# A change to a kernel

A Trainium2 kernel in raw Bass. Each change is traced through the code before it is run; then its result is given, and at the end why.

## The inputs

From the reference program:

~~~python
D_MODEL = 1024
BATCH = 1
SEQ = 1024
DEPTH = 1
CTX_LEN = 256
GRID_W = 64
MIX_WIDTH = D_MODEL
POOL_WIDTH = MIX_WIDTH // 2
POOL_GROUPS = 4
POOL_GROUP_W = POOL_WIDTH // POOL_GROUPS
POOL_WINDOWS = (2, 4, 8, 16)
GLA_WIDTH = MIX_WIDTH - POOL_WIDTH
GLA_HEADS = 4
GLA_DV = GLA_WIDTH // GLA_HEADS
GLA_DK = GLA_DV // 2
GLA_QK = GLA_HEADS * GLA_DK
GATE_RANK = 16
GATE_NORM = 16.0
CHUNK = 32
N_EXPERTS = 16
N_GROUPS = 4
EXPERTS_PER_GROUP = N_EXPERTS // N_GROUPS
TOP_K = 2
D_EXPERT = D_MODEL // 2
MOE_BLOCK = 128
N_MOD = 6
EPS = 1e-6
IN_SPLITS = (POOL_WIDTH, POOL_WIDTH + GLA_QK, POOL_WIDTH + 2 * GLA_QK,
             POOL_WIDTH + 2 * GLA_QK + GLA_WIDTH, POOL_WIDTH + 2 * GLA_QK + 2 * GLA_WIDTH)
IN_WIDTH = IN_SPLITS[-1] + 2 * GATE_RANK
kernel_name = "hybrid_pool_gla_moe_prefix_dit"
_drawn_inputs = setup_inputs
def setup_inputs(seed: int = 0) -> dict:
    key = jax.random.key(seed)
    ks = jax.random.split(key, 22)
    nrm = lambda kk, shape, scale: scale * jax.random.normal(kk, shape, jnp.float32)
    return {
        "x": nrm(ks[0], (BATCH, SEQ, D_MODEL), 1.0),
        "c": nrm(ks[1], (BATCH, D_MODEL), 1.0),
        "ctx": nrm(ks[2], (BATCH, CTX_LEN, D_MODEL), 1.0),
        "c_ctx": nrm(ks[3], (D_MODEL,), 1.0),
        "w_mod": nrm(ks[4], (DEPTH, D_MODEL, N_MOD * D_MODEL), 0.5 * D_MODEL ** -0.5),
        "b_mod": nrm(ks[5], (DEPTH, N_MOD * D_MODEL), 0.02),
        "norm1": 1.0 + nrm(ks[6], (DEPTH, D_MODEL), 0.05),
        "norm2": 1.0 + nrm(ks[7], (DEPTH, D_MODEL), 0.05),
        "w_in": nrm(ks[8], (DEPTH, D_MODEL, IN_WIDTH), D_MODEL ** -0.5),
        "w_gk2": nrm(ks[9], (DEPTH, 2, GATE_RANK, GLA_QK), GATE_RANK ** -0.5),
        "b_gk": nrm(ks[10], (DEPTH, 2, GLA_QK), 0.5),
        "w_pool": nrm(ks[11], (DEPTH, POOL_GROUPS, POOL_GROUP_W, POOL_GROUP_W), POOL_GROUP_W ** -0.5),
        "pool_scale": 1.0 + nrm(ks[12], (DEPTH, POOL_WIDTH), 0.1),
        "gla_gain": 1.0 + nrm(ks[13], (DEPTH, GLA_DV), 0.05),
        "w_out": nrm(ks[14], (DEPTH, MIX_WIDTH, D_MODEL), MIX_WIDTH ** -0.5),
        "w_router": nrm(ks[15], (D_MODEL, N_EXPERTS), D_MODEL ** -0.5),
        "router_bias": nrm(ks[16], (N_EXPERTS,), 0.01),
        "w1": nrm(ks[17], (DEPTH, N_EXPERTS, D_MODEL, D_EXPERT), D_MODEL ** -0.5),
        "w3": nrm(ks[18], (DEPTH, N_EXPERTS, D_MODEL, D_EXPERT), D_MODEL ** -0.5),
        "w2": nrm(ks[19], (DEPTH, N_EXPERTS, D_EXPERT, D_MODEL), D_EXPERT ** -0.5),
        "norm_f": 1.0 + nrm(ks[20], (D_MODEL,), 0.05),
    }
def setup_inputs(seed=0):
    import zlib
    import numpy as np
    out = dict(_drawn_inputs(seed))
    spreads = {}
    factors = {'ctx': 4.025, 'c_ctx': 4.714, 'gla_gain': 3.256}
    for name, (base, spread) in spreads.items():
        noise = np.random.default_rng([zlib.crc32(name.encode()), seed]).standard_normal(out[name].shape)
        drawn = base * np.exp(spread * noise) if base else spread * noise
        out[name] = __import__('jax').numpy.asarray(drawn.astype(out[name].dtype))
    for name, factor in factors.items():
        out[name] = (out[name] * factor).astype(out[name].dtype)
    return out
~~~

## The kernel

This version passes the check below. Parts that the changes do not touch are left out, as marked.

~~~python
from contextlib import ExitStack
import numpy as np
import concourse.bass as bass
from concourse import mybir
F32 = mybir.dt.float32
I32 = mybir.dt.int32
F32R = mybir.dt.float32r
ALU = mybir.AluOpType
ACT = mybir.ActivationFunctionType
AX = mybir.AxisListType
P = 128
D = 1024
KC = D // P
NX = 8
NCT = 2
NT = NX + NCT
N_MOD = 6
EPS = 1e-6
GRID_W = 64
GRID_H = NX * P // GRID_W
WINDOWS = (2, 4, 8, 16)
NG = len(WINDOWS)
HALF = 512
HEADS = 4
DV = 128
DK = 64
QK = HEADS * DK
# ... lines 28 to 37 stand in the diff
MAXB = 31
NB = MAXB + 1
UNIT = KC * HALF
BIG = 1.0e30
def box_inverse_counts():
    out = np.zeros((NG, GRID_H + GRID_W), np.float32)
    for g, w in enumerate(WINDOWS):
# ... lines 45 to 49 left out
def hybrid_block(nc, x, c, ctx_in, c_ctx, w_mod, b_mod, norm1, norm2, w_in, w_gk2, b_gk, w_pool,
                 pool_scale, gla_gain, w_out, w_router, router_bias, w1, w3, w2, norm_f, inv_counts, out):
    with ExitStack() as stack:
        def sb(name, shape, dt=F32):
            return stack.enter_context(nc.sbuf_tensor(name, shape, dt))
        def sem(name):
            return stack.enter_context(nc.semaphore(name))
        ARENA = 49152
        with nc.sbuf_tensor("arena", [P, ARENA], F32) as arena:
            pass
        def at(off, pattern=None, n=None, **dims):
            v = arena[:, off:off + n]
            return v.rearrange(pattern, **dims) if pattern else v
        O_HX = 2 * UNIT
        O_S = O_HX + KC * NT * P
        PART = KC * HC
        O_T = PART
        with nc.sbuf_tensor("low_even", [P, PART], F32R) as low_even, nc.sbuf_tensor("hx_h", [P, NT, KC, P], F32R) as hx_h, \
                nc.sbuf_tensor("hx_l", [P, NT, KC, P], F32R) as hx_l, nc.sbuf_tensor("low_odd", [P, PART], F32R) as low_odd, nc.sbuf_tensor("high", [P, PART], F32R) as high_part:
            pass
        hx = [hx_h, hx_l]
        O_L = O_T + NT * D
        O_ODD = O_T + NT * 2 * D
        raw_part = [at(0, None, PART), at(O_ODD, None, PART)]
        low_part = [low_even, low_odd]
        early_mod = [at(O_T + 4 * D + j * UNIT, "p (k n) -> p k n", UNIT, k=KC) for j in range(4)]
        out_w = [at(h * UNIT, "p (k n) -> p k n", UNIT, k=KC) for h in range(2)]
        with nc.sbuf_tensor("lead_l", [P, O_L], F32), nc.sbuf_tensor("hx_f", [P, NT, KC, P], F32) as hx_f:
            pass
        hx_full = [hx_f[:, t] for t in range(NT)]
        free_h, free_l = O_T + NX * D, O_L + NX * D
        state_in = [at((free_h, free_l)[t // 4] + (t % 4) * HALF, "p (d a n) -> p d a n", HALF, d=2, a=2) for t in range(NX)]
        O_F = O_S + NX * HALF
        O_Q = O_F + 4096
        qdec = at(O_Q, "p (t d a i) -> p t d a i", NX * HALF, t=NX, d=2, a=2)
        O_K = O_Q + NX * HALF
        kdec = at(O_K, "p (t d a i) -> p t d a i", NT * HALF, t=NT, d=2, a=2)
        O_V = O_K + NT * HALF
        vals = at(O_V, "p (t n) -> p t n", NT * HALF, t=NT)
        O_G = O_V + NT * HALF
# ... lines 90 to 104 stand in the diff
        w_gk = at(O_U + 2304, "p (d n) -> p d n", 2 * QK, d=2)[0:33]
        rT = at(O_U + 2816, None, NT * P)[0:33]
        boxa = at(free_h, "p (r w) -> p r w", 2048, r=32)
        boxb = at(free_l, "p (r w) -> p r w", 2048, r=32)
        smask = at(O_K + NX * HALF, "p (h d n) -> p h d n", 1024, h=2, d=2)
        ssum = at(O_V + NX * HALF, "p (h n) -> p h n", HALF, h=2)
        onorm = at(O_V + NX * HALF + HALF, None, HALF)
        x2 = at(O_L, "p (t n) -> p t n", NX * D, t=NX)
        g1b, a2b = (at(O_HX + i * D, None, D) for i in range(2))
        assert O_L == O_HX + UNIT
        s2b = at(O_F, None, D)
        hx2 = at(O_F + D, "p (s n) -> p s n", 2 * D, s=2)
        hx2T = at(O_F + 3 * D, None, D)
        cmpb = at(O_G, "p (b e) -> p b e", NB * NE, b=NB)
        slotw = at(O_G + D + 2 * NX * P + 2 * NX * NB, "p (s b) -> p s b", 2 * NX * NB, s=2 * NX)
        with nc.sbuf_tensor("lead_columns", [P, O_G + D], F32), \
                nc.sbuf_tensor("onehot", [P, 2 * NX, P], F32R) as onehot, nc.sbuf_tensor("slotv", [P, 2 * NX, NB], F32R) as slotv:
            pass
        PLACES = 4
        raw = sb("raw", [P, PLACES * UNIT])
        sb("gain_columns", [P, D])
        xTh = sb("xTh", [P, D], F32R)
# ... lines 127 to 132 left out
        xTl = sb("xTl", [P, D], F32R)
        hTh = sb("hTh", [P, HALF], F32R)
        hTl = sb("hTl", [P, HALF], F32R)
        O_E = O_U
        sb("row_columns", [P, ARENA - O_E])
        w_hi, w_lo = (w1h, w3h, w2h), (w1l, w3l, w2l)
        g2b = at(O_HX + NX * D, None, D)
        assert O_HX == 2 * UNIT and O_S == 4 * UNIT + 2 * D and O_Q == O_S + 2 * UNIT and O_U == O_Q + 4 * UNIT + 2 * D
        xg = at(O_E, None, D)
        hid = at(O_E + D, None, HALF)
        hsil = at(O_E + D + HALF, None, HALF)
        ysb = at(O_E + 2 * D, "p (s n) -> p s n", 2 * D, s=2)
        sqf = at(6 * D, None, D)
        nfb = at(7 * D, None, D)
# ... lines 147 to 167 left out
        wp = sb("wp", [P, NG, P])
        macc = wp[:, :, :].rearrange("p g n -> p (g n)")
        icnt = sb("icnt", [P, NG, GRID_H + GRID_W])
        w_rt = sb("w_rt", [P, KC, NE])
        bias_b = sb("bias_b", [P, NE])
        ps = stack.enter_context(nc.psum_tensor("ps", [P, 8, 512], F32))
        PADS = NX * P
        hx_dram = nc.dram_tensor("hx_rows", [PADS + P, D], F32).ap()
        x_dram = nc.dram_tensor("x_rows", [PADS + P, D], F32).ap()
        m_dram = nc.dram_tensor("mod_rows_dram", [8, HALF], F32).ap()
        names = """consts pads_ready silu_copied small_loaded small_turned small_ready silu_ready mod_used mod_row mod_turned mod_added mod_ready
            late_used macc_ready mrow_done mrow_ready m_chain bmod_loaded mrow_stored bcast_loaded g2_loaded nf_loaded
            ss_ready pow_ready scaled turned hx_a hx_v hx_high hx_low part_high part_split half_used wp_loaded
            rw_loaded gk_loaded r_done rT_ready lg_done lg_abs lg_exp lg_ln sp_ready cum_done cum_read
            proj_done ev_a ev_v pool_w_loaded
# ... lines 183 to 191 left out
        S = {n: sem(n) for n in names}
        row_loaded = [sem(f"row_loaded{t}") for t in range(NT)]
        mod_loaded = [sem(f"mod_loaded{j}") for j in range(4)]
        part_loaded, late_loaded, out_loaded = ([sem(f"{n}{i}") for i in range(2)] for n in ("part_loaded", "late_loaded", "out_loaded"))
        hx2_stored, stored = ([sem(f"{n}{i}") for i in range(2)] for n in ("hx2_stored", "stored"))
        w_loaded, w_high, w_split = ([sem(f"{n}_{w}") for w in ("w1", "w3", "w2")] for n in ("w_loaded", "w_high", "w_split"))
# ... lines 198 to 204 left out
            ins.then_inc(S[name], 1)
            eng.wait_ge(S[name], count[0])
        wmod_v = w_mod[0].rearrange("(k p) n -> p k n", p=P)
        win_v = w_in[0].rearrange("(k p) n -> p k n", p=P)
# ... lines 209 to 225 stand in the diff
                 ("g", COL_G), ("g", COL_G + HC)]
        part_of = {}
        for n, g in enumerate(groups):
            part_of[n] = {"v": g[1], "u": 2 + g[1] // 2, "k": 4, "q": 5, "g": 6 + g[1]}[g[0]]
        part_first = [min(n for n in part_of if part_of[n] == m) for m in range(len(parts))]
        part_end = [max(n for n in part_of if part_of[n] == m) + 1 for m in range(len(parts))]
        def by_rows(m):
            return parts[m][0] in "vg"
        def block_end(m, c):
            return max(n for n, g in enumerate(groups) if part_of[n] == m and (g[1] % 2) == c) + 1
# ... lines 236 to 264 stand in the diff
        def steps():
            fwd = [NX, NX + 1] + list(range(NX))
            bwd = [NX + 1, NX] + list(range(NX - 1, -1, -1))
            return list(zip(fwd, bwd))
        NTE = NX * NE
        rt = {}
        rt_at = O_U
        for n, shape in dict(sbias=[NX, NE], hi=[32, 2], lo=[32, 2], t1=[32, 1], t2=[32, 1],
# ... lines 273 to 276 left out
                             blkf=[2, NX], posf=[2, NX], prior=[NX, 2 * NGR]).items():
            width = shape[0] * shape[1]
            rt[n] = at(rt_at, "p (a b) -> p a b", width, a=shape[0])
            rt_at += width
        assert rt_at <= ARENA
        cmp16 = at(O_G + HALF, "p (e k) -> p e k", NE * KC, e=NE)
# ... lines 283 to 308 left out
        def _(sp):
            def load_rows(t):
                src = x[0, t * P:(t + 1) * P, :] if t < NX else ctx_in[0, (t - NX) * P:(t - NX + 1) * P, :]
                sp.dma_start(rows[t], src).then_inc(row_loaded[t], 16)
# ... lines 313 to 322 stand in the diff
                else:
                    sp.wait_ge(S["mod_turned"], 1)
                col, k = (4 + q // 4) * HALF, 2 * (q % 4)
                sp.dma_start(late_in[:, q % 2], wmod_v[:, k:k + 2, col:col + HALF]).then_inc(late_loaded[q % 2], 16)
            for j in range(3):
                load_mod(j)
            load_rows(0)
# ... lines 330 to 341 stand in the diff
            load_part(7)
            for h in range(2):
                sp.wait_ge(S["proj_done"], group_no[("g", 1, 1 + 4 * h)] + 1)
                sp.dma_start(out_w[h], wout_v[:, :, h * HALF:(h + 1) * HALF]).then_inc(out_loaded[h], 16)
            def load_expert(e, turn, first=False):
                for j, w in enumerate((w1, w3, w2)):
                    n = 3 * turn + j
                    if first and n < 2:
                        sp.wait_ge(S["y_done"], 2 * (NX - 1) + j + 1)
                    elif first and n == 2:
                        sp.wait_ge(S["pads_stored"], 16 * 2)
                        sp.wait_ge(S["x2_stored"], 16 * NX)
                        sp.wait_ge(S["hx2_ready"], NX)
                    elif not (first and n == 3):
                        sp.wait_ge(w_split[(j + 2) % 3], 2 * e - (2 if j == 0 else 0))
                        sp.sem_inc(S["split_seen"], 1)
                    if not (first and turn == 0):
                        sp.wait_ge(w_loaded[j], 16 * e)
                    k = KC if j < 2 else 4
                    sp.dma_start(raw[:, (n % PLACES) * UNIT:][:, 0:UNIT].rearrange("p (k n) -> p k n", k=k),
                                 w[0, bass.ds(e, 1)].rearrange("o (k p) n -> p (o k) n", p=P)).then_inc(w_loaded[j], 16)
            for e in range(PLACES):
                load_expert(e, e, first=True)
            with sp.Fori(1, NE // PLACES) as group:
                for turn in range(PLACES):
                    load_expert(group * PLACES + turn, turn)
            for done in w_split:
                sp.wait_ge(done, 2 * NE)
            sp.wait_ge(S["moe_done"], 1)
            for t in range(NX):
                sp.dma_start(x2[:, t, :], x_dram[t * P:(t + 1) * P, :]).then_inc(row_loaded[t], 16)
            for t in range(NX):
                sp.wait_ge(S["fout_ready"], t + 1)
                sp.dma_start(out[0, t * P:(t + 1) * P, :], x2[:, t, :]).then_inc(stored[t % 2], 16)
            for par in range(2):
                sp.wait_ge(stored[par], 16 * NX // 2)
        @block.gpsimd
        def _(pool):
# ... lines 380 to 389 left out
            link(pool, cc, pool.memset(rT[32:33, :], 1.0))
# ... lines 391 to 408 left out
            for d in range(2):
                link(pool, cc, pool.tensor_scalar(tri[:, d, 0:P], tri[:, d, 0:P], midc[:, d:d + 1], None, ALU.subtract))
# ... lines 411 to 416 left out
            pool.dma_start(w_r[:, :, :], win_v[:, :, COL_R:COL_R + RANK2]).then_inc(S["rw_loaded"], 16)
# ... lines 418 to 428 left out
            for t in range(NT):
                pool.wait_ge(S["ss_ready"], t + 1)
                pool.tensor_scalar(stat[:, NT + t:NT + t + 1], stat[:, t:t + 1], 1.0 / D, EPS, ALU.mult, ALU.add)\
# ... lines 432 to 442 left out
            for t in range(NX + 1):
# ... lines 444 to 448 left out
                if t >= 1:
                    u = t - 1
                    pool.wait_ge(S["ss2_ready"], u + 1)
                    link(pool, bc, pool.tensor_scalar(stat[:, NT + u:NT + u + 1], stat[:, u:u + 1], 1.0 / D, EPS, ALU.mult, ALU.add))
# ... lines 453 to 498 left out
            for t, n in FIN_GROUPS:
                pool.wait_ge(S["fss_ready"], t + n)
                link(pool, bc, pool.tensor_scalar(stat[:, NT + t:NT + t + n], stat[:, t:t + n], 1.0 / D, EPS, ALU.mult, ALU.add))
# ... lines 502 to 504 left out
        def _(act):
# ... lines 506 to 518 left out
            def square(t):
                act.wait_ge(row_loaded[t], 16)
                act.activation(sq0, rows[t], ACT.Square, accum_out=stat[:, t:t + 1])\
                    .then_inc(S["ss_ready"], 1)
                act.wait_ge(S["ss_ready"], t + 1)
            def mod_out(j):
                act.wait_ge(S["mod_used"], j + 1)
                act.activation(mod_rows[:, j * HALF:(j + 1) * HALF], ps[:, 4 + j, :], ACT.Copy).then_inc(S["mod_row"], 1)
            def hx_out(t):
                if t == 0:
                    act.wait_ge(S["mod_ready"], 2)
                which = 0 if t < NX else 1
                act.wait_ge(S["turned"], t + 1)
                for k in range(4, KC):
                    ins = act.activation(hx_full[t][:, k, :], ps[:, 3, (k - 4) * P:(k - 3) * P],
                                         ACT.Identity, bias=mod[:, 0, k, which:which + 1], scale=a1[:, k, which:which + 1])
                ins.then_inc(S["hx_a"], 1)
            def hx_high(t):
                act.wait_ge(S["hx_a"], t + 1)
                act.wait_ge(S["hx_v"], t + 1)
# ... lines 539 to 547 stand in the diff
                act.wait_ge(S["lg_done"], t + 1)
                if t >= 4:
                    act.wait_ge(S["cum_done"], t - 3)
                act.activation(spl[:, t % 4, :], ps[:, 2 + t % 2, :], ACT.Abs).then_inc(S["lg_abs"], 1)
# ... lines 552 to 566 left out
            def evacuate(n):
                g = groups[n]
                if evac[n][0] != "ev_a":
                    return
                ev(n)
# ... lines 572 to 577 stand in the diff
                        act.wait_ge(S["late_used"], len(QUARTERS))
                    out_ap, func = gate[:, g[2], g[1] * HC:(g[1] + 1) * HC], ACT.Silu
                act.activation(out_ap, ps[:, bank_of(n), 0:HALF if g[0] == "u" else HC], func).then_inc(S["ev_a"], 1)
            for j in range(3):
                mod_out(j)
            square(0)
            square(1)
            mod_out(3)
            part_high(0, 0)
# ... lines 587 to 605 stand in the diff
                    decays(n - LAG_L - 1)
                for m, i in pieces_at.get(n, ()):
                    part_high(m, i)
            evacuate(group_no[("g", 0, NX - 1)])
            for n in range(NT + 1):
                if n < NT:
# ... lines 612 to 614 left out
                    act.activation(ktok[:, :, :, :].rearrange("p d a n -> p (d a n)"), ps[:, 4, :], ACT.Copy).then_inc(S["kt_ready"], 1)
                if 1 <= n <= NX:
                    evacuate(group_no[("g", 1, n - 1)])
            act.wait_ge(S["proj_done"], len(groups))
            for t in range(NX):
                act.dma_start(x2[:, t, :], x[0, t * P:(t + 1) * P, :]).then_inc(row_loaded[t], 16)
            for first, dst in ((0, g1b), (4, a2b), (2, s2b)):
                act.dma_start(dst, m_dram[first:first + 2, :].rearrange("(o k) p -> o (k p)", o=1).partition_broadcast(P))\
                    .then_inc(S["bcast_loaded"], 16)
            act.dma_start(hx2T, norm2.partition_broadcast(P)).then_inc(S["bcast_loaded"], 16)
            def turned_out(u, h):
# ... lines 626 to 628 left out
                act.activation(hx2T[:, h * HALF:(h + 1) * HALF], ps[:, 7, :], ACT.Copy).then_inc(S["hx2T_ready"], 1)
            def mixed_pool(g):
                for h in range(2):
                    act.wait_ge(S["mixp_done"], 2 * g + h + 1)
                    act.activation(uT[:, g, h * HALF:(h + 1) * HALF], ps[:, 5 + h, :], ACT.Copy,
# ... lines 634 to 638 left out
            for t in range(NX + 2):
# ... lines 640 to 656 left out
                if t < NX:
                    act.wait_ge(S["ot_done"], t + 1)
                    act.activation(gate[:, t, :], ps[:, 4, :], ACT.Copy, scale=small[:, 84:85]).then_inc(S["mixg_ready"], 1)
# ... lines 660 to 676 left out
            def high(j, base, k):
                act.activation(half_of(j, w_hi[j][:, :], k), half_of(j, raw[:, bass.ds(base, UNIT)], k), ACT.Copy).then_inc(w_high[j], 1)
# ... lines 679 to 684 left out
            def turn_out(b):
                act.wait_ge(S["x_turned"], b + 1)
                act.activation(xTh[:, :], ps[:, 0:2, :].rearrange("p h n -> p (h n)"), ACT.Copy).then_inc(S["xh_ready"], 1)
# ... lines 688 to 690 left out
            def hidden_high(b, k):
                act.wait_ge(S["htb" if k else "hta"], b + 1)
                act.activation(hTh[:, k * 256:(k + 1) * 256], ps[:, 5, k * 256:(k + 1) * 256], ACT.Copy)\
# ... lines 694 to 744 left out
        def _(dve):
# ... lines 746 to 750 left out
            def scale_rows(t):
                dve.wait_ge(S["pow_ready"], t + 1)
                dve.tensor_scalar(rows[t], rows[t], stat[:, 2 * NT + t:2 * NT + t + 1], None, ALU.mult)\
                    .then_inc(S["scaled"], 1)
            def hx_out(t):
                which = 0 if t < NX else 1
                dve.wait_ge(S["turned"], t + 1)
                for k in range(4):
                    ins = dve.tensor_scalar(hx_full[t][:, k, :], ps[:, 2, k * P:(k + 1) * P],
                                            a1[:, k, which:which + 1], mod[:, 0, k, which:which + 1], ALU.mult, ALU.add)
                ins.then_inc(S["hx_v"], 1)
            def hx_low(t):
                dve.wait_ge(S["hx_high"], t + 1)
# ... lines 764 to 771 stand in the diff
            b_cols = small[:, 32:80].rearrange("p (s k) -> p s k", s=N_MOD)
            for w in range(2):
                dve.tensor_tensor(mod[:, 0:2, :, w], ps[:, 4, 0:32].rearrange("p (s k w) -> p s k w", s=2, w=2)[:, :, :, w],
                                  b_cols[:, 0:2, :], ALU.add).then_inc(S["mod_added"], 1)
# ... lines 776 to 778 left out
                                         op0=ALU.add, op1=ALU.mult).then_inc(S["mod_ready"], 1)
            dve.wait_ge(S["mod_ready"], 2)
            dve.wait_ge(S["silu_copied"], 1)
            hx_out(0)
# ... lines 783 to 791 stand in the diff
                i, part = q // 4, q % 4
                dve.wait_ge(late_loaded[q % 2], 16 * (q // 2 + 1))
                if part == 0 and i >= 1:
                    dve.wait_ge(S["mrow_done"], i)
# ... lines 796 to 807 left out
            def late_row(i):
                dve.wait_ge(S["mrow_done"], i + 1)
                dve.wait_ge(S["bmod_loaded"], 16 * (i + 1))
                if i >= 1:
                    dve.wait_ge(S["mrow_stored"], 16 * i)
                dve.tensor_tensor(mrow, ps[0:1, 7, :], bmod_row, ALU.add).then_inc(S["mrow_ready"], 1)
            def rank_out(n):
# ... lines 815 to 821 stand in the diff
                dve.scalar_tensor_tensor(out=spl[:, t % 4, :], in0=ps[:, 2 + t % 2, :], scalar=0.0, in1=spl[:, t % 4, :],
                                         op0=ALU.min, op1=ALU.subtract).then_inc(S["sp_ready"], 1)
            def pool_steps():
                dve.wait_ge(S["pool_w_loaded"], 48)
                dve.wait_ge(S["proj_done"], group_no[("k", 1, 2)] + 1)
                for g, w in enumerate(WINDOWS):
# ... lines 828 to 859 left out
                    ug = uT[:, g, :].rearrange("p (r w) -> p r w", w=GRID_W)
                    dve.tensor_tensor(ug, dst[:, :, 0:GRID_W], ug, ALU.subtract).then_inc(S["pooled"], 1)
                    dve.wait_ge(S["pooled"], g + 1)
                    yield
            def evacuate(n):
                g = groups[n]
                if evac[n][0] != "ev_v":
                    return
                dve.wait_ge(S["proj_done"], n + 1)
                if g[0] == "v":
                    dve.tensor_copy(vals[:, g[2], g[1] * HC:(g[1] + 1) * HC], ps[:, bank_of(n), 0:HC]).then_inc(S["ev_v"], 1)
# ... lines 871 to 874 left out
                for d in range(2):
# ... lines 876 to 879 left out
                    else:
                        qd = qdec[:, t0:t0 + m, d, a, :]
                        ins = dve.scalar_tensor_tensor(out=qd, in0=proj_out, scalar=DK ** -0.5, in1=qd,
                                                       op0=ALU.mult, op1=ALU.mult)
                ins.then_inc(S["ev_v"], 1)
# ... lines 885 to 914 stand in the diff
            for n, tt in enumerate(steps()):
                if n >= 1:
                    dve.wait_ge(S["state_step"], n)
# ... lines 918 to 929 left out
                for d in range(2):
                    t = tt[d]
                    for a in range(2):
                        kv = ps[:, 5, (2 * d + a) * P:(2 * d + a + 1) * P]
                        if n >= 1:
                            ins = dve.scalar_tensor_tensor(out=state[:, d, a, :], in0=kv, scalar=dec2[:, t, d, a:a + 1],
                                                           in1=state[:, d, a, :], op0=ALU.mult, op1=ALU.add)
# ... lines 937 to 942 stand in the diff
                dve.tensor_tensor(hx2[:, u % 2, cols], ps[:, 5 + h, :], g1b[:, cols], ALU.mult).then_inc(S["gated"], 1)
                dve.wait_ge(S["gated"], 2 * u + h + 1)
                dve.tensor_tensor(x2[:, u, cols], x2[:, u, cols], hx2[:, u % 2, cols], ALU.add).then_inc(S["x2_ready"], 1)
# ... lines 946 to 1022 left out
            for k, oh in enumerate(("oh1", "oh2")):
# ... lines 1024 to 1039 left out
            first = cb[:, 7:7 + NE].unsqueeze(1).broadcast_to([P, NX, NE])
# ... lines 1041 to 1049 left out
            v(dve.scalar_tensor_tensor(out=R["rank"], in0=first, scalar=float(P),
                                       in1=ps[:, 7, 0:NTE].rearrange("p (t e) -> p t e", e=NE), op0=ALU.mult, op1=ALU.add))
            for k, oh in enumerate(("oh1", "oh2")):
# ... lines 1053 to 1057 left out
            v(dve.tensor_tensor(R["blkf"], R["dest"], R["posf"], ALU.subtract))
# ... lines 1059 to 1076 left out
            for k in range(2):
                dve.wait_ge(w_high[0], k + 1)
                dve.tensor_tensor(half_of(0, w1l[:, :], k), half_of(0, raw[:, 0:UNIT], k), half_of(0, w1h[:, :], k).bitcast(F32), ALU.subtract)\
# ... lines 1080 to 1083 left out
            dve.tensor_tensor(half_of(1, w3l[:, :], 0), half_of(1, raw[:, UNIT:2 * UNIT], 0), half_of(1, w3h[:, :], 0).bitcast(F32), ALU.subtract)\
# ... lines 1085 to 1088 left out
            def turn_out(b):
                dve.wait_ge(S["xh_ready"], b + 1)
                dve.tensor_tensor(xTl[:, :], ps[:, 0:2, :].rearrange("p h n -> p (h n)"), xTh[:, :].bitcast(F32), ALU.subtract)\
                    .then_inc(S["xT_ready"], 1)
            def low(j, base, e, k):
                dve.wait_ge(w_high[j], 2 * e + (k + 1))
                dve.sem_inc(S["high_seen"], 1)
                dve.tensor_tensor(half_of(j, w_lo[j][:, :], k), half_of(j, raw[:, bass.ds(base, UNIT)], k),
                                  half_of(j, w_hi[j][:, :], k).bitcast(F32), ALU.subtract).then_inc(w_split[j], 1)
# ... lines 1098 to 1103 left out
            def hidden_low(b, k):
                cols = slice(k * 256, (k + 1) * 256)
                dve.wait_ge(S["hTh_b" if k else "hTh_a"], b + 1)
                dve.tensor_tensor(hTl[:, cols], ps[:, 5, cols], hTh[:, cols].bitcast(F32), ALU.subtract)\
# ... lines 1108 to 1153 left out
        def _(pe):
# ... lines 1155 to 1157 left out
            def turn_rows(t):
                pe.wait_ge(S["scaled"], t + 1)
                if t >= 1:
                    pe.wait_ge(S["hx_a"], t)
                    pe.wait_ge(S["hx_v"], t)
                for k in range(KC):
                    ins = pe.transpose(ps[:, 2 + k // 4, (k % 4) * P:(k % 4 + 1) * P],
                                       rows[t][:, k * P:(k + 1) * P], ident[:, :])
                ins.then_inc(S["turned"], 1)
            def modulation(j):
# ... lines 1168 to 1171 left out
                for k in range(KC):
                    g = k % 4
                    ins = pe.matmul(ps[RANK2 * g:RANK2 * (g + 1), 4 + j, :], silu_p[:, k, :], w[:, k, :], start=(k < 4), stop=(k >= 4))
                ins.then_inc(S["mod_used"], 1)
            def turn_mod(j):
                pe.wait_ge(S["mod_row"], j + 1)
                for m in range(4):
                    col = 8 * j + 2 * m
                    ins = pe.matmul(ps[:, 4, col:col + 2], mod_rows[:, j * HALF + m * P:j * HALF + (m + 1) * P], sel[:, :],
                                    start=True, stop=True)
                if j == 3:
                    ins.then_inc(S["mod_turned"], 1)
# ... lines 1184 to 1187 left out
                if j >= 1:
                    turn_mod(j - 1)
            turn_mod(2)
            turn_rows(0)
# ... lines 1192 to 1198 stand in the diff
                first, count = rows_of(n)
# ... lines 1200 to 1206 stand in the diff
            def proj(n):
                g, m = groups[n], part_of[n]
                if bank_before(n) >= 0:
# ... lines 1210 to 1217 stand in the diff
                    t, out_ap = g[2], ps[:, bank_of(n), 0:HC]
                else:
                    c, (t0, count) = g[1] % 2, tok_groups[g[2]]
                    pe.wait_ge(S["part_split"], 2 * m + c + 1)
                    out_ap = ps[:, bank_of(n), 0:count * P]
                for k in range(KC):
                    if by_rows(m) and n == part_first[m] and k % 4 == 0:
                        pe.wait_ge(S["part_split"], 2 * m + k // 4 + 1)
                    for i, (x_, w_) in enumerate(((0, 0), (0, 1), (1, 0))):
                        if by_rows(m):
                            ins = pe.matmul(out_ap, hx[x_][:, t, k, :], w[w_][:, k, :],
                                            start=(k == 0 and i == 0), stop=(k == KC - 1 and i == 2))
# ... lines 1230 to 1236 stand in the diff
                if t == 0:
                    pe.wait_ge(S["gk_loaded"], 48)
                    pe.wait_ge(S["consts"], 25)
                    pe.wait_ge(S["hx_a"], NT)
                    pe.wait_ge(S["hx_v"], NT)
                pe.wait_ge(S["rT_ready"], t + 1)
                if t >= 2:
                    pe.wait_ge(S["sp_ready"], t - 1)
                pe.matmul(ps[:, 2 + t % 2, :], rT[:, t * P:(t + 1) * P], w_gk[:, :, :].rearrange("p d n -> p (d n)"),
                          start=True, stop=True).then_inc(S["lg_done"], 1)
            def cumulate(t):
                pe.wait_ge(S["sp_ready"], t + 1)
                if t >= 1:
                    pe.wait_ge(S["cum_read"], t)
                for d in range(2):
                    for a in range(2):
                        col = (2 * d + a) * P
                        ins = pe.matmul(ps[:, 5 + d, a * (P + 1):(a + 1) * (P + 1)], spl[:, t % 4, col:col + P], tri[:, d, :],
                                        start=True, stop=True)
                ins.then_inc(S["cum_done"], 1)
            def late_turn(i):
                pe.wait_ge(S["macc_ready"], i + 1)
                if i >= 1:
                    pe.wait_ge(S["mrow_ready"], i)
# ... lines 1261 to 1271 stand in the diff
                    logits(n - LAG_L)
                if 0 <= n - LAG_C < NT:
                    cumulate(n - LAG_C)
            def turn_k(n):
# ... lines 1276 to 1281 left out
            for n, tt in enumerate(steps()):
# ... lines 1283 to 1295 left out
                if n < NX:
                    proj(group_no[("g", 1, n)])
# ... lines 1298 to 1342 left out
            def project_out(t, h):
                pe.wait_ge(out_loaded[h], 16)
                w = out_w[h]
                if h == 0:
                    pe.wait_ge(S["mixg_ready"], t + 1)
                    if t == 0:
                        pe.wait_ge(S["mixp_ready"], 2 * NG)
                if t >= 1:
                    pe.wait_ge(S["gated"], 2 * (t - 1) + h + 1)
                for k in range(KC):
                    m = uT[:, k, t * P:(t + 1) * P] if k < NG else gate[:, t, (k - NG) * P:(k - NG + 1) * P]
# ... lines 1354 to 1418 left out
            def product(out_ap, parts, lhs, w_parts, cols, start, stop):
                for n, (l, w) in enumerate(((0, 0), (0, 1), (1, 0))):
                    ins = pe.matmul(out_ap, parts[l][:, lhs], w_parts[w][:, cols], start=start and n == 0, stop=stop and n == 2)
                return ins
            turn_block(0)
            with pe.Fori(0, NB // 2) as pair:
                i = pair * 2
                for s in range(2):
                    with pe.If(i + s < nb):
                        b = i + s
                        e, _ = entry(pe, b)
# ... lines 1430 to 1439 left out
                        for q, done in enumerate(("l1b", "l1c")):
                            for k in range(KC):
                                if k == 0:
                                    pe.wait_ge(w_split[1], 2 * e + (q + 1))
                                col = k * HALF + q * 256
                                ins = product(ps[:, 3 + q, 0:256], x_parts, slice(k * P, (k + 1) * P), (w3h, w3l),
                                              slice(col, col + 256), k == 0, k == KC - 1)
# ... lines 1447 to 1455 left out
                        for k in range(4):
# ... lines 1457 to 1460 left out
                            for h in range(2):
                                col = k * D + h * HALF
                                ins = product(ps[:, 6 + h, :], h_parts, slice(k * P, (k + 1) * P), (w2h, w2l),
                                              slice(col, col + HALF), k == 0, k == 3)
# ... lines 1465 to 1474 left out
_OUT = (1, NX * P, D)
def kernel(**inputs):
# ... lines 1477 to 1483 left out
    for name, a in values:
        arrays[f"in_{name}_dram"] = a
        args.append(nc.dram_tensor(f"in_{name}_dram", a.shape, _mybir.dt.from_np(a.dtype), kind="ExternalInput").ap())
    args.append(nc.dram_tensor("out_dram", _OUT, F32, kind="ExternalOutput").ap())
# ... lines 1488 to 1490 left out
~~~

## The check

Each version is built for the chip and then run in the instruction-level simulator with its race detector on. The run must end, and the outputs must be finite and agree with the reference within bounds. A version can fail by a data race, a semaphore race, a deadlock, NaN or inf, wrong values, a read of memory that it has not written, or a refusal by the build. The simulator fills memory that was never written with NaN and refuses most reads of bytes that still belong to an earlier tile.

## Change 1, to the kernel above

~~~diff
--- before.py
+++ after.py
@@ -28,10 +28,10 @@
 RANK2 = 32
 GATE_NORM = 16.0
 COL_U, COL_Q, COL_V, COL_G, COL_R = 0, HALF, HALF + 2 * QK, 2 * HALF + 2 * QK, 3 * HALF + 2 * QK
-LAG_L, LAG_C = 10, 13
-R_STEPS = {3: (0, 4), 7: (4, 4), 9: (8, 2)}
+LAG_L, LAG_C = 15, 17
+R_STEPS = {7: (0, 4), 15: (4, 4), 18: (8, 2)}
 HC = HALF // 2
-QUARTERS = ([10 + q for q in range(10)] + [20 + q // 2 for q in range(16)] + [28 + q for q in range(6)])
+QUARTERS = ([4 + 4 * q // 3 for q in range(12)] + [20 + q // 2 for q in range(16)] + [28 + q for q in range(4)])
 MID = P // 2
 NE = 16
 NGR = 4
@@ -90,15 +90,21 @@
         gate = at(O_G, "p (t n) -> p t n", NX * HALF, t=NX)
         O_U = O_G + NX * HALF
         uT = at(O_U, "p (g t) -> p g t", NG * NX * P, g=NG)
-        ROWS = NT - 1
-        rows_at = [O_Q + t * D for t in range(ROWS)] + [O_V + NX * HALF]
-        assert O_Q + ROWS * D == O_V
+        rows_at = [O_K + 3 * D, O_K + 4 * D, O_Q, O_Q + D, O_K, O_K + D, O_K + 2 * D, O_V + NX * HALF]
+        rows_at += rows_at[0:2]
+        assert O_K + 5 * D == O_V
         rows = [at(off, None, D) for off in rows_at]
         spl = at(O_G, "p (s n) -> p s n", 4 * HALF, s=4)
         mod_rows = at(O_G, None, 4 * HALF)
         late_in = at(O_G + 4 * HALF, "p (s k n) -> p s k n", 4 * HALF, s=2, k=2)
         with nc.sbuf_tensor("lead_u", [P, O_U], F32), nc.sbuf_tensor("rank_w", [P, KC, RANK2], F32) as w_r:
             pass
+        with nc.sbuf_tensor("lead_v1", [P, O_Q + 4 * HALF], F32), nc.sbuf_tensor("high_v1", [P, PART], F32R) as high_v1:
+            pass
+        with nc.sbuf_tensor("lead_q", [P, O_G + 4 * HALF], F32), nc.sbuf_tensor("high_q", [P, PART], F32R) as high_q:
+            pass
+        raw_u0 = at(O_U + 256, None, PART)
+        high_of = {1: high_v1, 5: high_q}
         sq0 = at(O_U + 256, None, D)
         small_rows = at(O_U + 1280, None, P)[0:85]
         silu_p = at(O_U + 1408, "p (k n) -> p k n", KC * RANK2, k=KC)
@@ -209,17 +215,17 @@
         wout_v = w_out[0].rearrange("(k p) n -> p k n", p=P)
         tok_groups = [(0, 4), (4, 4), (8, 2)]
         FIN_GROUPS = [(0, 1), (1, 1), (2, 2), (4, 2), (6, 2)]
-        groups = ([("v", h, t) for h in range(2) for t in range(NT)] + [("u", p, g) for p in range(NG) for g in range(2)]
+        groups = ([("v", h, t) for t in range(NT) for h in range(2)] + [("u", p, g) for p in range(NG) for g in range(2)]
                   + [("k", a, 2) for a in range(2)] + [("k", a, g) for a in range(2) for g in range(2)]
                   + [("q", a, g) for a in range(2) for g in range(2)] + [("g", h, t) for h in range(2) for t in range(NX)])
         NV = 2 * NT
+        group_no = {g: n for n, g in enumerate(groups)}
         PB = 4
+        RING = NV + 2 * NG
         def bank_of(n):
-            return n % 2 if n < NV else n % PB
+            return n % 2 if n < RING else n % PB
         def bank_before(n):
-            if n < NV + 2:
-                return n - 2
-            return {NV + 2: -1, NV + 3: -1}.get(n, n - PB)
+            return n - 2 if n < RING + 2 else {RING + 2: -1, RING + 3: -1}.get(n, n - PB)
         def rows_of(n):
             return R_STEPS.get(n, (0, 0))
         parts = [("v", COL_V), ("v", COL_V + HC), ("u", COL_U), ("u", COL_U + HC), ("k", COL_Q + QK), ("q", COL_Q),
@@ -236,29 +242,38 @@
         def piece(view, m, i):
             v = view.rearrange("p (k n) -> p k n", k=KC)
             return v[:, 4 * i:4 * (i + 1), :] if by_rows(m) else v[:, :, i * P:(i + 1) * P]
+        def high_for(m):
+            return high_of.get(m, high_part)
+        def raw_for(m):
+            return raw_u0 if m == 2 else raw_part[m % 2]
         def piece_free(m, i):
-            if by_rows(m) and by_rows(m - 1):
-                return (S["half_used"], m // 4 + 1) if i == 0 else (S["proj_done"], part_end[m - 1])
-            if by_rows(m) or by_rows(m - 1):
-                return S["proj_done"], part_end[m - 1]
+            if m == 7:
+                return (S["half_used"], 1) if i == 0 else (S["proj_done"], part_end[6])
+            if m in (2, 6):
+                return S["proj_done"], part_end[m - 2]
+            if m == 5:
+                return S["proj_done"], group_no[("k", 1, 0)]
             return S["proj_done"], block_end(m - 1, i)
         pieces_at = {}
-        for m in range(1, len(parts)):
+        for m in range(2, len(parts)):
             for i in range(2):
-                last = part_end[m - 1] if by_rows(m) or by_rows(m - 1) else block_end(m - 1, i)
-                pieces_at.setdefault(last - 1, []).append((m, i))
+                step = {2: part_end[0] - 1, 5: group_no[("k", 1, 0)] + i, 6: group_no[("q", 0, 1)], 7: part_end[6] - 1}.get(m)
+                pieces_at.setdefault(block_end(m - 1, i) - 1 if step is None else step, []).append((m, i))
+        turn_after = {1: 2, **{2 * (t - 2): t for t in range(3, NT)}}
+        hx_at = {n + 1: t for n, t in turn_after.items()}
+        scale_at = {2 * (t - 2) - 1: t for t in range(3, NT)}
+        square_at = {2 * (t - 2) - 3: t for t in range(4, NT)}
         late_turn_at = {QUARTERS[4 * i + 3] + 1: i for i in range(8)}
         evac = {}
         na = nv = 0
         for n, g in enumerate(groups):
-            on_act = g[0] in "ug" or (g[0] == "v" and g[2] % 2 == 0)
+            on_act = g[0] in "ugv"
             if on_act:
                 na += 1
                 evac[n] = ("ev_a", na)
             else:
                 nv += 1
                 evac[n] = ("ev_v", nv)
-        group_no = {g: n for n, g in enumerate(groups)}
         def evacuated(g):
             s, v = evac[group_no[g]]
             return S[s], v
@@ -313,10 +328,13 @@
             def load_mod(j):
                 sp.dma_start(early_mod[j], wmod_v[:, :, j * HALF:(j + 1) * HALF]).then_inc(mod_loaded[j], 16)
             def load_part(m):
-                if m >= 2:
+                if m == 2:
+                    sp.wait_ge(S["mod_turned"], 1)
+                    sp.wait_ge(S["ss_ready"], NT)
+                elif m >= 3:
                     sp.wait_ge(S["proj_done"], part_end[m - 2])
                 col = parts[m][1]
-                sp.dma_start(raw_part[m % 2].rearrange("p (k n) -> p k n", k=KC), win_v[:, :, col:col + HC]).then_inc(part_loaded[m % 2], 16)
+                sp.dma_start(raw_for(m).rearrange("p (k n) -> p k n", k=KC), win_v[:, :, col:col + HC]).then_inc(part_loaded[m % 2], 16)
             def load_late(q):
                 if q >= 2:
                     sp.wait_ge(S["late_used"], q - 1)
@@ -330,12 +348,15 @@
             load_rows(1)
             load_mod(3)
             load_part(0)
-            for t in range(2, NT):
+            load_rows(2)
+            load_part(1)
+            for t in range(3, NT):
+                if t >= 8:
+                    sp.wait_ge(S["turned"], t - 7)
                 load_rows(t)
-            load_part(1)
             for q in range(len(QUARTERS)):
                 for m in range(2, 6):
-                    if q == {2: 2, 3: 12, 4: 19, 5: 27}[m]:
+                    if q == {2: 9, 3: 14, 4: 22, 5: 30}[m]:
                         load_part(m)
                 load_late(q)
             load_part(6)
@@ -539,9 +560,9 @@
                 act.activation(hx_h[:, t], hx_full[t], ACT.Copy).then_inc(S["hx_high"], 1)
             def part_high(m, i):
                 act.wait_ge(part_loaded[m % 2], 16 * (m // 2 + 1))
-                if m >= 1:
+                if m >= 2:
                     act.wait_ge(*piece_free(m, i))
-                act.activation(piece(high_part[:, :], m, i), piece(raw_part[m % 2], m, i), ACT.Copy).then_inc(S["part_high"], 1)
+                act.activation(piece(high_for(m)[:, :], m, i), piece(raw_for(m), m, i), ACT.Copy).then_inc(S["part_high"], 1)
             def ev(n):
                 act.wait_ge(S["proj_done"], n + 1)
             def decays(t):
@@ -572,6 +593,8 @@
                 if g[0] == "v":
                     out_ap, func = vals[:, g[2], g[1] * HC:(g[1] + 1) * HC], ACT.Copy
                 elif g[0] == "u":
+                    if g[1:] == (2, 0):
+                        act.wait_ge(S["lg_done"], NT)
                     out_ap, func = uT[:, g[1], g[2] * HALF:(g[2] + 1) * HALF], ACT.Copy
                 else:
                     if g[1:] == (0, 0):
@@ -587,19 +610,21 @@
             hx_out(0)
             hx_high(0)
             part_high(0, 1)
-            square(2)
             hx_out(1)
             hx_high(1)
+            square(2)
+            part_high(1, 0)
+            part_high(1, 1)
             square(3)
             for n in range(group_no[("g", 1, 0)]):
-                if n + 2 < NT:
-                    hx_out(n + 2)
+                if n in hx_at:
+                    hx_out(hx_at[n])
                 if n >= 1:
                     evacuate(n - 1)
-                if n + 2 < NT:
-                    hx_high(n + 2)
-                if n + 4 < NT:
-                    square(n + 4)
+                if n in hx_at:
+                    hx_high(hx_at[n])
+                if n in square_at:
+                    square(square_at[n])
                 if 0 <= n - LAG_C - 1 < NT:
                     decay_exp(n - LAG_C - 1)
                 if 0 <= n - LAG_L - 1 < NT:
@@ -764,8 +789,8 @@
                 dve.tensor_tensor(hx_l[:, t], hx_full[t], hx_h[:, t].bitcast(F32), ALU.subtract).then_inc(S["hx_low"], 1)
             def part_low(m, i):
                 dve.wait_ge(S["part_high"], 2 * m + i + 1)
-                dve.tensor_tensor(piece(low_part[m % 2][:, :], m, i), piece(raw_part[m % 2], m, i),
-                                  piece(high_part[:, :], m, i).bitcast(F32), ALU.subtract).then_inc(S["part_split"], 1)
+                dve.tensor_tensor(piece(low_part[m % 2][:, :], m, i), piece(raw_for(m), m, i),
+                                  piece(high_for(m)[:, :], m, i).bitcast(F32), ALU.subtract).then_inc(S["part_split"], 1)
             scale_rows(0)
             scale_rows(1)
             dve.wait_ge(S["mod_turned"], 1)
@@ -783,9 +808,11 @@
             part_low(0, 0)
             hx_low(0)
             part_low(0, 1)
-            scale_rows(2)
             hx_out(1)
             hx_low(1)
+            part_low(1, 0)
+            part_low(1, 1)
+            scale_rows(2)
             sc = ("s_chain", [0])
             mc = ("m_chain", [0])
             def late_sum(q):
@@ -815,7 +842,7 @@
                 first, count = rows_of(n)
                 dve.wait_ge(S["r_done"], 1 + list(R_STEPS).index(n))
                 for c in range(count):
-                    dve.tensor_copy(rT[0:32, (first + c) * P:(first + c + 1) * P], ps[RANK2 * c:RANK2 * (c + 1), 6, 0:P])\
+                    dve.tensor_copy(rT[0:32, (first + c) * P:(first + c + 1) * P], ps[RANK2 * c:RANK2 * (c + 1), 4, 0:P])\
                         .then_inc(S["rT_ready"], 1)
             def softplus(t):
                 dve.wait_ge(S["lg_ln"], t + 1)
@@ -885,30 +912,28 @@
             pooling = pool_steps()
             pool_from = group_no[("k", 1, 2)] + 2
             for n in range(group_no[("g", 1, 0)]):
-                if n + 2 < NT:
-                    hx_out(n + 2)
+                if n in hx_at:
+                    hx_out(hx_at[n])
                 if n - 1 in R_STEPS:
                     rank_out(n - 1)
                 if n >= 1:
                     evacuate(n - 1)
-                if n + 3 < NT:
-                    scale_rows(n + 3)
-                if n + 2 < NT:
-                    hx_low(n + 2)
+                if n in scale_at:
+                    scale_rows(scale_at[n])
+                if n in hx_at:
+                    hx_low(hx_at[n])
                 if 0 <= n - LAG_C < NT:
                     softplus(n - LAG_C)
-                if n - 1 in late_turn_at:
-                    late_row(late_turn_at[n - 1])
+                for m, i in pieces_at.get(n, ()):
+                    part_low(m, i)
                 for q, at_step in enumerate(QUARTERS):
                     if at_step == n:
                         late_sum(q)
                 if n >= pool_from:
-                    for _ in range(3 if n < group_no[("g", 0, 0)] else 1):
+                    for _ in range(2 if n < group_no[("g", 0, 0)] else 1):
                         next(pooling, None)
-                for m, i in pieces_at.get(n, ()):
-                    part_low(m, i)
-            for _ in pooling:
-                pass
+                if n - 1 in late_turn_at:
+                    late_row(late_turn_at[n - 1])
             dve.wait_ge(S["mrow_stored"], 16 * 8)
             link(dve, sc, dve.tensor_tensor(dec[:, :, :, :].rearrange("p t d a -> p (t d a)"), dec1[:, :, :, :].rearrange("p t d a -> p (t d a)"),
                                             dec2[:, :, :, :].rearrange("p t d a -> p (t d a)"), ALU.mult))
@@ -937,6 +962,9 @@
                         else:
                             ins = dve.tensor_scalar(state[:, d, a, :], kv, dec2[:, t, d, a:a + 1], None, ALU.mult)
                 ins.then_inc(S["state_step"], 1)
+                next(pooling, None)
+            for _ in pooling:
+                pass
             def residual(u, h):
                 cols = slice(h * HALF, (h + 1) * HALF)
                 dve.wait_ge(S["y_done"], 2 * u + h + 1)
@@ -1192,7 +1220,7 @@
             modulation(3)
             turn_mod(3)
             def rank_rows(n):
-                if n == 3:
+                if n == 7:
                     pe.wait_ge(S["rw_loaded"], 16)
                 else:
                     pe.wait_ge(S["rT_ready"], rows_of(n)[0])
@@ -1200,7 +1228,7 @@
                 for k in range(KC):
                     for part in range(2):
                         for c in range(count):
-                            ins = pe.matmul(ps[RANK2 * c:RANK2 * (c + 1), 6, 0:P], w_r[:, k, :],
+                            ins = pe.matmul(ps[RANK2 * c:RANK2 * (c + 1), 4, 0:P], w_r[:, k, :],
                                             hx[part][:, first + c, k, :].bitcast(F32), start=(k == 0 and part == 0),
                                             stop=(k == KC - 1 and part == 1))
                 ins.then_inc(S["r_done"], 1)
@@ -1210,8 +1238,8 @@
                     s, v = evac[bank_before(n)]
                     pe.wait_ge(S[s], v)
                 elif n >= NV:
-                    pe.wait_ge(S["sp_ready"], n - NV + 7)
-                w = [p_[:, :].rearrange("p (k n) -> p k n", k=KC) for p_ in (high_part, low_part[m % 2])]
+                    pe.wait_ge(S["sp_ready"], NT)
+                w = [p_[:, :].rearrange("p (k n) -> p k n", k=KC) for p_ in (high_for(m), low_part[m % 2])]
                 if g[0] == "v" and g[1] == 0:
                     pe.wait_ge(S["hx_low"], g[2] + 1)
                 if by_rows(m):
@@ -1230,7 +1258,7 @@
                         else:
                             ins = pe.matmul(out_ap, w[w_][:, k, c * P:(c + 1) * P], hx[x_][:, t0:t0 + count, k, :],
                                             start=(k == 0 and i == 0), stop=(k == KC - 1 and i == 2))
-                    if k == 3 and n + 1 == part_end[m] and m in (0, 6):
+                    if k == 3 and n + 1 == part_end[m] and m == 6:
                         ins.then_inc(S["half_used"], 1)
                 ins.then_inc(S["proj_done"], 1)
             def logits(t):
@@ -1261,11 +1289,11 @@
                 pe.matmul(ps[0:1, 7, :], ones[:, 0:1], macc, start=True, stop=True).then_inc(S["mrow_done"], 1)
             turn_rows(1)
             for n in range(group_no[("g", 1, 0)]):
+                proj(n)
+                if n in turn_after:
+                    turn_rows(turn_after[n])
                 if n in late_turn_at:
                     late_turn(late_turn_at[n])
-                proj(n)
-                if n + 2 < NT:
-                    turn_rows(n + 2)
                 if n in R_STEPS:
                     rank_rows(n)
                 if 0 <= n - LAG_L < NT:
~~~

### Trace

1. Hunks in diff order.
 - Constants: `LAG_L, LAG_C`, `R_STEPS`, `QUARTERS` (12+16+4 = 32 entries).
 - Places: `rows_at` is a ring of 8; new `high_v1`, `high_q`, `raw_u0`.
 - Groups: v pairs interleave; `RING`, `bank_of`, `bank_before` change.
 - `piece_free`, `pieces_at`, `turn_after`, `hx_at`, `scale_at`, `square_at` are new or changed; v evacuation moves to ACT.
 - SP: `load_part` waits, order of row loads, q points of the part loads.
 - ACT: `part_high` buffers, `lg_done` wait before u(2,0), preamble, loop order.
 - DVE: `part_low` buffers, preamble, rank output from bank 4, loop order, pooling tail moved into the state loop.
 - PE: rank bank 6 to 4, `sp_ready` wait, `half_used` only for m=6, `late_turn` after `proj`.

2. Offsets in fp32 columns: O_T 2048, O_L 12288, O_ODD 22528, `high_part` 24576..26624, O_Q 26624, O_K 30720, O_V 35840, O_G 40960, O_U 45056. Rows 0,1 sit at 33792 and 34816, rows 2,3 at 26624 and 27648, rows 4..6 at 30720..33792, row 7 at 39936. `high_v1` is 28672..30720, clear of every row. `high_q` is O_G+2048 = 43008..45056, exactly the bytes of `late_in`. `raw_u0` is 45312..47360, ending where `w_gk` starts. No allocation grows, since these are overlays.

3. Group numbers: v 0..19, u 20..27, k(0,2) 28, k(1,2) 29, k(0,0) 30, k(0,1) 31, k(1,0) 32, k(1,1) 33, q 34..37, g(0,t) 38..45.

4. Do the row loads overwrite live rows? Row 8 waits `turned` >= 1 and row 9 waits 2, so the transposes that last read those slots have completed, and square and scale come before them. Turning 1 stands before the PE loop, and its inputs (rows 0 and 1, the four mods) are loaded earlier on SP. No cycle.

5. Row and token timing: `turn_after` gives t=2 after step 1, t=3 after 2, t=9 after 14. `hx_at` is one step later, so hx(9) is at 15. proj(18) is v(0,9), waiting `hx_low` 10. Rank steps 7, 15 and 18 need tokens up to 3, 7 and 9, whose v projections (6, 14, 18) precede on PE. `logits(0)` at 15 waits `hx_a`, `hx_v` = 10, met by hx(9) from the turn after 14. Closed.

6. Is `high_v1` overwritten by `qdec` (t=4 starts at 28672) while part 1 is still read? The last read is proj(19). `cumulate(4)` is at PE step 21, after proj(21). The body of `decay_exp` is left out, but it runs at n = t+18 = 22 on ACT, whose evacuation of 20 already waited `proj_done` 21. That covers proj(19).

7. Does the u(0,0) evacuation, writing 45056..45568, overtake `part_low(2,1)` reading `raw_u0` from 45312? proj(20) itself waits only for `part_split` 5. However `logits(4)`, at PE step 19 before proj(20), waits `sp_ready` >= 3, which is `softplus(2)`. DVE issues that at step 19, after `part_low(2,1)` at step 18, and the Trainium skill describes the VectorE queue as strict FIFO. Ordered.

8. u(2,0) against `rT` and `w_gk`: ACT waits `lg_done` 10. `logits(9)` is at PE step 24 and needs `sp_ready` 8, which is `softplus(7)` at DVE step 24, fed by ACT work at step 23. No cycle.

9. `load_part(2)` at q=9 waits `ss_ready` 10: square(9) is at ACT step 11. Quarter 9 is consumed at DVE step 16, so SP does not hold up anything needed sooner.

10. Is `high_q` written only after `late_in` is finished? The writer is `part_high(5, i)`, at ACT steps 32 and 33. Its waits are `part_loaded[1]` >= 48 and `piece_free(5)`, i.e. `proj_done` >= 32, meaning proj(0..31). Pieces of m=5 are column halves of every k, so piece 0 spans both `late_in` slots (43008 and 44032).

11. The users of `late_in` at that time: quarters 28, 29, 30, 31 are summed on DVE at steps 28, 29, 30, 31. SP loads quarter 30 after `late_used` 29 and quarter 31 after `late_used` 30.

12. What does `part_loaded[1]` 48 prove? `load_part(5)` is issued at q == 30, before `load_late(30)`. SP has then passed only `load_late(29)`, whose wait is `late_used` >= 28. So quarters 30 and 31 are loaded after the part load is issued.

13. What does `proj_done` >= 32 prove about DVE? proj(28) and proj(29) wait evacuations 26 and 27, both ACT, and `part_split` 9 and 10; `part_low(4,1)` is at DVE step 27. `late_turn` keys are `QUARTERS[4i+3]+1`: i=6 uses index 27 (step 27), key 28, so PE has seen quarters through 27. i=7 uses index 31 (step 31), key 32, and now runs after proj(32). proj(30) and proj(31) have `bank_before` -1 and wait `sp_ready` 10, which is `softplus(9)` at DVE step 26. The first wait on a DVE evacuation past these is proj(32), on group 28. So 32 projections can finish with DVE before `late_sum(28)`.

14. Does ACT itself carry another wait? Steps 29..32 evacuate only n=28..31, which are k groups on `ev_v` and return at once. Decay work ends at step 27 (`n - LAG_C - 1` = 9). The `late_used` == 32 wait is only in the g(0,0) evacuation, at ACT step 39, after both pieces.

15. So ACT writes `high_q` with no order against the DMA loads of quarters 30 and 31 or the DVE reads of quarters 28..31. These are different engines with nothing between them.

16. Remaining places: the pooling tail now runs among the state steps, and `boxa` and `boxb` (10240.., 20480..) share bytes with `state_in`. The yields in lines 828 to 859 and the writer in 918 to 929 are left out, so this stays open. Bank 4 for the rank product is clear of `bank_of` until step 31 (31 % 4 = 3, banks 0..3 only).

17. Forecast: the `high_q` overlay on `late_in` is met first and needs no unseen line. `proj_done` 32 stands in for `late_used` 32 but does not imply it. A race detector should report unordered accesses to 43008..45056; with unlucky timing the values would also be wrong.

Verdict before the run: it fails with a data race (chance of passing: 13 in 100).

### Result

The version failed with a data race.

~~~text
RaceCondition: Single-core race (core 0)
WRITE(high_q) without proper synchronization with prior op READ(arena) which is DVE instruction #169, but this WRITE is only synchronized with DVE instructions through #159.
Prior Instruction I-2040 : DVE TensorScalarPtr wait:S[late_loaded0]>=256 out=[dt.float32@wp_set:[[512, 128], [1, 512]]] in=[dt.float32@arena_set+43008:[[49152, 128], [1, 512]], dt.float32@silu_c_set+4:[[8, 128], [1, 1]], dt.float32@wp_set:[[512, 128], [1, 512]]] op0=AluOpType.mult reverse0=False op1=AluOpType.add reverse1=False apply_transpose=False is_tensor_scalar_addr=False is_scalar_tensor_tensor=True is_tensor_tensor_scan=False negate_second_output=False  update:S[m_chain]++1
Current Instruction I-1084 : ACT Activation wait:S[proj_done]>=32 out=[dt.float32r@high_q_set:[[2048, 128], [256, 8], [1, 128]]] in=[dt.float32@arena_set+22528:[[49152, 128], [256, 8], [1, 128]], 0, 1, 0] func=ActivationFunctionType.Copy  update:S[part_high]++1
~~~

## Trying a fix

Step 15 found it. `late_loaded0` 256 marks DVE #169 as quarter 30 reading 43008; I-1084 waits only `proj_done` 32. `piece_free(5)` must wait `late_used` 32. Step 16's printed overlap, `boxa`/`boxb` with `state_in`, likewise needs pooling drained before token 7 or 0 enters at state step 2.

~~~diff
--- before.py
+++ after.py
@@ -253,5 +253,5 @@
                 return S["proj_done"], part_end[m - 2]
             if m == 5:
-                return S["proj_done"], group_no[("k", 1, 0)]
+                return S["late_used"], len(QUARTERS)
             return S["proj_done"], block_end(m - 1, i)
         pieces_at = {}
@@ -964,6 +964,7 @@
                 ins.then_inc(S["state_step"], 1)
                 next(pooling, None)
-            for _ in pooling:
-                pass
+                if n == 1:
+                    for _ in pooling:
+                        pass
             def residual(u, h):
                 cols = slice(h * HALF, (h + 1) * HALF)
~~~

The 32nd `late_used` follows every DVE read of `late_in`, and those follow the loads. No cycle: `late_sum(31)` sits at DVE step 31, before `part_low(5, 0)`, and quarters 30 and 31 need only `proj_done` 28 and earlier sums. Draining at state step 1 precedes the first state entering a token below 8. Left-out state-loop waits and faults later than ACT step 32 remain the risk; passing is likelier than not. Chance of passing: 71 in 100.

The patched version passed the check.

The pass confirms that the `late_used` wait stops the reported race; the patched version was not run on a chip. It cures the fault and keeps `high_q` on `late_in`. That `late_used` 32 follows every read rests on left-out lines 796 to 807. "need only `proj_done` 28" fits SP's loads; `late_sum(31)` also follows `evacuate(30)`, which waits `proj_done` 31. The pooling drain guesses at left-out yields, gives up interleaving after state step 1, and no run tested it alone.

## Why change 1 failed

The deciding rule: an overwrite must be ordered after every earlier load into those bytes and every earlier read of them has finished. Before the change all parts were split into `high_part`, which lies outside `late_in`, and the `gate` writes over `late_in` stood behind ACT's wait for `len(QUARTERS)` late sums. The Trainium skill says engines run in parallel and unsynchronised access to the same memory is a real hazard, so a chip could read wrong late modulation weights or lose `high_q` data to the DMA.

The trace in hindsight. The forecast was right, by the real cause; steps 10 to 15 decided it, and their numbers recount correctly. Steps 6 and 8 lean on the left-out bodies of the decay work. Step 7 says that proj(20) waits only for `part_split` 5, but it also waits for evacuation 18 through `bank_before`; the conclusion of the step stands. Step 16's "until step 31" sets a limit that does not exist, since `bank_of` gives only banks 0 to 3 at every step. Step 16's doubt about `boxa` and `boxb` against `state_in` is not settled: the patched version drains the pooling at state step 1, and no run kept the longer tail with the `late_used` wait, so nothing shown here tells whether it was a fault.

To carry over. When a new buffer is overlaid on a staging area, find the last load into it and the last read, and check that what orders the writer implies that both are done; a counter from another engine's progress (`proj_done`) proves only that engine's own work up to that count and what it had waited for by then.
